# A change to a kernel

A Trainium2 kernel in raw Bass. Each change is traced through the code before it is run; then its result is given, and at the end why.

## The inputs

From the reference program:

~~~python
D_MODEL = 1024
BATCH = 1
SEQ = 512
DEPTH = 2
GRID_W = 64
Q_BLOCK = 128
HEAD_DIM = 64
EPS = 1e-6
A_HEADS = 8
A_KV_HEADS = 2
A_GROUP = A_HEADS // A_KV_HEADS
A_WIDTH = A_HEADS * HEAD_DIM
A_KV_WIDTH = A_KV_HEADS * HEAD_DIM
ROPE_THETA = 10000.0
B_WIDTH = D_MODEL // 2
B_GROUPS = 8
CONV_WIDTH = 31
EVEN_IN = A_WIDTH + 2 * A_KV_WIDTH + 2 * B_WIDTH
EVEN_MIX = A_WIDTH + B_WIDTH
C_HEADS = 8
C_HEAD_DIM = D_MODEL // (2 * C_HEADS)
C_WIDTH = 2 * C_HEADS * C_HEAD_DIM
ODD_IN = 3 * C_WIDTH
REL_BUCKETS = 32
REL_MAX_DIST = 128
MOE_GROUPS = 4
MOE_PER_GROUP = 8
MOE_EXPERTS = MOE_GROUPS * MOE_PER_GROUP
MOE_TOPK = 2
MOE_HIDDEN = 512
MOE_BLOCK = 128
N_EVEN = (DEPTH + 1) // 2
N_ODD = DEPTH // 2
kernel_name = 'hybrid_gqa_conformer_diffattn_hmoe_encoder'
_drawn_inputs = setup_inputs
def setup_inputs(seed: int = 0) -> dict:
    key = jax.random.key(seed)
    ks = jax.random.split(key, 32)
    f32 = jnp.float32
    def nrm(k, shape, scale):
        return jax.random.normal(k, shape, f32) * scale
    def gain(k, shape):
        return 1.0 + 0.02 * jax.random.normal(k, shape, f32)
    D = D_MODEL
    return {
        'x': jax.random.normal(ks[0], (BATCH, SEQ, D), f32),
        'norm_mix': gain(ks[1], (DEPTH, D)),
        'norm_ffn': gain(ks[2], (DEPTH, D)),
        'norm_final': gain(ks[3], (D,)),
        'ev_w_in': nrm(ks[4], (N_EVEN, D, EVEN_IN), D ** -0.5),
        'ev_q_norm': gain(ks[5], (N_EVEN, HEAD_DIM)),
        'ev_k_norm': gain(ks[6], (N_EVEN, HEAD_DIM)),
        'ev_conv_w': nrm(ks[7], (N_EVEN, CONV_WIDTH, B_WIDTH), CONV_WIDTH ** -0.5),
        'ev_conv_b': nrm(ks[8], (N_EVEN, B_WIDTH), 0.02),
        'ev_gn_g': gain(ks[9], (N_EVEN, B_WIDTH)),
        'ev_gn_b': nrm(ks[10], (N_EVEN, B_WIDTH), 0.02),
        'ev_w_out': nrm(ks[11], (N_EVEN, EVEN_MIX, D), EVEN_MIX ** -0.5),
        'od_w_in': nrm(ks[12], (N_ODD, D, ODD_IN), D ** -0.5),
        'od_lam_q1': nrm(ks[13], (N_ODD, C_HEAD_DIM), 0.1),
        'od_lam_k1': nrm(ks[14], (N_ODD, C_HEAD_DIM), 0.1),
        'od_lam_q2': nrm(ks[15], (N_ODD, C_HEAD_DIM), 0.1),
        'od_lam_k2': nrm(ks[16], (N_ODD, C_HEAD_DIM), 0.1),
        'od_subln': gain(ks[17], (N_ODD, 2 * C_HEAD_DIM)),
        'od_w_out': nrm(ks[18], (N_ODD, C_WIDTH, D), C_WIDTH ** -0.5),
        'rel_bias': nrm(ks[19], (REL_BUCKETS, C_HEADS), 0.5),
        'moe_w_group': nrm(ks[20], (DEPTH, D, MOE_GROUPS), D ** -0.5),
        'moe_b_group': nrm(ks[21], (DEPTH, MOE_GROUPS), 0.01),
        'moe_w_expert': nrm(ks[22], (DEPTH, D, MOE_EXPERTS), D ** -0.5),
        'moe_b_expert': nrm(ks[23], (DEPTH, MOE_EXPERTS), 0.01),
        'moe_w1': nrm(ks[24], (DEPTH, MOE_EXPERTS, D, MOE_HIDDEN), D ** -0.5),
        'moe_w3': nrm(ks[25], (DEPTH, MOE_EXPERTS, D, MOE_HIDDEN), D ** -0.5),
        'moe_w2': nrm(ks[26], (DEPTH, MOE_EXPERTS, MOE_HIDDEN, D), MOE_HIDDEN ** -0.5),
    }
def setup_inputs(seed=0):
    import zlib
    import numpy as np
    out = dict(_drawn_inputs(seed))
    spreads = {}
    factors = {'norm_final': 9.07,
     'ev_q_norm': 5.047,
     'ev_k_norm': 4.614,
     'moe_b_group': 15.189,
     'od_subln': 3.725,
     'moe_b_expert': 2.721}
    for name, (base, spread) in spreads.items():
        noise = np.random.default_rng([zlib.crc32(name.encode()), seed]).standard_normal(out[name].shape)
        drawn = base * np.exp(spread * noise) if base else spread * noise
        out[name] = __import__('jax').numpy.asarray(drawn.astype(out[name].dtype))
    for name, factor in factors.items():
        out[name] = (out[name] * factor).astype(out[name].dtype)
    return out
~~~

## The kernel

This version passes the check below. Parts that the changes do not touch are left out, as marked.

~~~python
import math
P = 128
T, D = 512, 1024
TT, KD = T // P, D // P
DEPTH = 2
HD = 64
A_HEADS, A_KV = 8, 2
A_HEADS_PER_KV = A_HEADS // A_KV
CONV_W = 31
C_HEADS = 8
NG, NPG, NE = 4, 8, 32
FH = 512
FK = FH // P
HH = FH // 2
SLOT = 64
NBLK = NE + 2 * T // SLOT
RING = 3
LAM_INIT = 0.8 - 0.6 * math.exp(-0.3 * 1)
NB_L0, NB_L1 = 6, 8
REL = 1024
RB_W = T + 3 * P
# ... lines 22 to 28 stand in the diff
C_W = _at
P_COLS = {}
_at = 0
for _n, _w in (("nmix", 2 * KD), ("nffn", 2 * KD), ("qn", HD), ("kn", HD), ("convw", 4 * CONV_W), ("convb", 4),
               ("gng", 4), ("gnb", 4), ("subln", 1), ("lam", 4 * HD), ("relb", 8),
# ... lines 34 to 37 left out
def build(nc, x, consts, params, bucket, norm_final, ev_w_in, ev_w_out, od_w_in, od_w_out, w1, w3, w2, out):
# ... lines 39 to 43 left out
    ALU, ACT, AX = mybir.AluOpType, mybir.ActivationFunctionType, mybir.AxisListType.X
    ctx = ExitStack()
    with ctx:
        base = (nc.sbuf_base + 127) // 128 * 128
        size_of = {F32: 4, F32R: 4, BF16: 2, I32: 4, U32: 4}
        class Region:
            def __init__(self, at, size):
                self.at, self.end = at, at + size
            def take(self, name, shape, dt=F32):
                n = size_of[dt]
                for s in shape[1:]:
                    n *= s
                n = (n + 31) // 32 * 32
                t = nc.alloc_sbuf_tensor_at(name, shape, dt, offset=self.at)
                self.at += n
                assert self.at <= self.end, name
                return t
        KB = 1024
# ... lines 62 to 66 left out
        ring_at = rows_at + 16 * KB
        tail_at = ring_at + 144 * KB
        tail_size = nc.sbuf_usable_end - tail_at
        X = keep.take("X", [P, TT, D])
# ... lines 71 to 75 left out
        def cst(name):
            a, w = C_COLS[name]
            return CT[:, a:a + w]
# ... lines 79 to 82 left out
        HN = rows.take("HN", [P, TT, D])
        PT = Region(rows_at, 16 * KB).take("PT", [P, 2, TT, T])
# ... lines 85 to 96 left out
        for s in range(RING):
            W13.append(ring.take(f"w13_{s}", [P, 2, KD, FH]))
            W2.append(ring.take(f"w2_{s}", [P, FK, D]))
        hTf = Region(ring_at + 128 * KB, 16 * KB).take("hTf", [P, KD, T])
        YG = Region(ring_at + 96 * KB, 32 * KB).take("YG", [P, 2 * TT, D])
        gfin = Region(ring_at, 4 * KB).take("gfin", [P, D])
        m0 = Region(ring_at + 32 * KB, 112 * KB)
        hi0, lo0 = m0.take("hi0", [P, KD, T], F32R), m0.take("lo0", [P, KD, T], F32R)
# ... lines 105 to 107 left out
        v0 = m0.take("v0", [P, TT, P])
        sg0 = m0.take("sg0", [P, 4, T])
        hpad = m0.take("hpad", [P, 4, T + CONV_W - 1])
        kvT = sg0[:, 0:2, :]
        ctmp = Region(ring_at + 96 * KB, 8 * KB).take("ctmp", [P, 4, T])
# ... lines 113 to 118 stand in the diff
        hi1, lo1 = m1.take("hi1", [P, KD, T], F32R), m1.take("lo1", [P, KD, T], F32R)
        qT1 = m1.take("qT1", [P, 8, T])
        kT1 = m1.take("kT1", [P, 8, T])
        v1 = m1.take("v1", [P, TT, D])
        kz1 = m1.take("kz1", [P, 2, 2, T])
        Wb = m1.take("Wb", [P, 2, RB_W])
        Pm = m1.take("Pm", [P, 2, 2, T])
        osb = m1.take("osb", [P, 3, T])
        tl = Region(tail_at, tail_size)
        bkt = tl.take("bkt", [32, REL])
# ... lines 129 to 134 stand in the diff
        msum = tl.take("msum", [P, 2, T])
        tl = Region(tail_at, tail_size)
        slotsel = tl.take("slotsel", [P, 8, SLOT])
        blksel = tl.take("blksel", [P, 8, NBLK + 1])
        sm = Region(small_at, 8 * KB)
        mx = sm.take("mx", [P, 64])
        nmx = sm.take("nmx", [P, 64])
        ssum = sm.take("ssum", [P, 64])
        rsum = sm.take("rsum", [P, 64])
        ssq = sm.take("ssq", [P, 40])
        gc = sm.take("gc", [P, 2, TT, HD])
        gs = sm.take("gs", [P, 2, TT, HD])
        sm = Region(small_at, 8 * KB)
        logT = sm.take("logT", [NG + NE, T])
        lg = sm.take("lg", [P, TT, NG + NE])
        g8 = sm.take("g8", [P, TT, 8])
        gm = sm.take("gm", [P, TT, 8])
        gi = sm.take("gi", [P, TT, 8], U32)
        em = sm.take("em", [P, TT, 8])
        ei = sm.take("ei", [P, TT, 8], U32)
        r4 = sm.take("r4", [P, 12, TT])
        ohg = sm.take("ohg", [P, TT, NG])
        elw = sm.take("elw", [P, TT, NG, NPG])
        elg = sm.take("elg", [P, TT, NPG])
        eid = sm.take("eid", [P, TT, 2])
        OH = sm.take("OH", [P, TT, 2, NE])
        Mb = sm.take("Mb", [P, TT, NE], BF16)
        sm2 = Region(tail_at + 4 * KB, tail_size - 4 * KB)
        pk = sm2.take("pk", [P, TT, 2, NE])
        keep2 = Region(keep.at, keep.end - keep.at)
# ... lines 165 to 168 left out
        idxI = keep2.take("idxI", [SLOT, NBLK + 1], U32)
        icol = keep2.take("icol", [SLOT, 1], U32)
# ... lines 171 to 174 left out
        nbb = keep2.take("nbb", [NE, P], BF16)
        thrm = keep2.take("thrm", [P, 8, 7])
        B = [ctx.enter_context(nc.psum_tensor(f"bank{i}", [P, 512], F32)) for i in range(8)]
        hn_dram = [nc.dram_tensor(f"hn_dram{l}", (T, D), F32, kind="Internal").ap() for l in range(DEPTH)]
        y_dram = [nc.dram_tensor(f"y_dram{l}", (NBLK * SLOT, D), F32, kind="Internal").ap() for l in range(DEPTH)]
# ... lines 180 to 186 stand in the diff
        s_sq, s_rstd, s_hn, s_htps, s_hi, s_lo = (sem(n) for n in ("s_sq", "s_rstd", "s_hn", "s_htps", "s_hi", "s_lo"))
        s_raw = [sem("s_raw0"), sem("s_raw1")]
# ... lines 189 to 195 stand in the diff
        s_qktr, s_qk = sem("s_qktr"), sem("s_qk")
        s_gmean, s_gcen, s_gsq, s_gvar, s_grs, s_gnr, s_gy = (sem(n) for n in ("s_gmean", "s_gcen", "s_gsq", "s_gvar", "s_grs", "s_gnr", "s_gy"))
        s_s = [sem("s_s0"), sem("s_s1")]
        s_mx = [sem("s_mx0"), sem("s_mx1")]
# ... lines 200 to 208 stand in the diff
        s_ps2, s_kz, s_kzz, s_wb = sem("s_ps2"), sem("s_kz"), sem("s_kzz"), [sem("s_wb0"), sem("s_wb1")]
        s_osb, s_osq, s_ms, s_ors, s_on = (sem(n) for n in ("s_osb", "s_osq", "s_ms", "s_ors", "s_on"))
        s_hfa, s_hfd = sem("s_hfa"), sem("s_hfd")
        s_oln, s_orms = sem("s_oln"), sem("s_orms")
        s_mix = [sem("s_mix0"), sem("s_mix1")]
        def sems2(name):
            return [sem(f"{name}_{l}") for l in range(DEPTH)]
        s_hnst, s_lgps, s_lgT, s_lgtr, s_rt, s_M, s_gexp, s_rank, s_cnt, s_nb, s_bst, s_sel, s_idx, s_tabs = (
            sem(n) for n in ("s_hnst", "s_lgps", "s_lgT", "s_lgtr", "s_rt", "s_M", "s_gexp", "s_rank", "s_cnt", "s_nb", "s_bst",
                             "s_sel", "s_idx", "s_tabs"))
        s_w13 = [[sem(f"s_w13_{l}_{s}") for s in range(RING)] for l in range(DEPTH)]
        s_w2 = [[sem(f"s_w2_{l}_{s}") for s in range(RING)] for l in range(DEPTH)]
# ... lines 221 to 223 left out
        s_yg = [sem(f"s_yg_{j}") for j in range(2 * TT)]
        s_all = sem("s_all")
        s_mo = sems2("s_mo")
        s_out, s_cbf, s_y0 = sem("s_out"), sem("s_cbf"), sem("s_y0")
# ... lines 228 to 246 left out
        def split_hi(act, G, k):
# ... lines 248 to 257 left out
            act.activation(whi[:, u % 4, 0:w], raw[:, c % 2, k % 4, 0:w], ACT.Copy).then_inc(s_uhi, 1)
        def split_lo(dve, G, k):
# ... lines 260 to 263 left out
            dve.tensor_tensor(wlo[:, u % 4, 0:w], raw[:, c % 2, k % 4, 0:w],
                              whi[:, u % 4, 0:w].bitcast(F32), ALU.subtract).then_inc(s_ulo, 1)
        def dense(pe, G, hi, lo, after=None, chunk=None):
# ... lines 267 to 271 left out
            for k in range(KD):
# ... lines 273 to 276 left out
                for a in range(n_banks):
                    b = B[4 * (G % 2) + a][:, :]
                    t = slice(a * P, a * P + P)
                    for n, (wp, xp) in enumerate(((whi, hi), (wlo, hi), (whi, lo))):
# ... lines 281 to 284 left out
                        last = pe.matmul(b, lhsT, rhs, start=(k == 0 and n == 0), stop=(k == KD - 1 and n == 2))
# ... lines 286 to 305 left out
        def _(sp):
            for t in range(TT):
                sp.dma_start(X[:, t, :], x[0, t * P:t * P + P, :]).then_inc(s_x[t], 16)
            sp.dma_start(CT[:, :], consts).then_inc(s_const, 16)
            sp.dma_start(PR[:, :], params).then_inc(s_const, 16)
            load_group(sp, 0)
            sp.dma_start(bkt[:, :], bucket).then_inc(s_bkt, 16)
            load_group(sp, 1)
            sp.wait_ge(s_line, 2)
            sp.dma_start(skew_dram, line[:, :].unsqueeze(1).broadcast_to([8, P, REL])).then_inc(s_line_st, 16)
# ... lines 316 to 324 left out
            for l in range(DEPTH):
# ... lines 326 to 330 left out
                else:
# ... lines 332 to 340 left out
                    for h in range(2, C_HEADS):
                        sp.wait_ge(s_mx[1], 8 * (h - 1))
                        load_bias(sp, h)
                    load_group(sp, NB_L0 + NB_L1 - 1)
                if l == 0:
                    sp.wait_ge(s_cat[0], 8)
                    sp.wait_ge(s_y0, 32)
                else:
                    sp.wait_ge(s_o[1], C_HEADS)
# ... lines 350 to 369 left out
                    load_w2(l, s, e)
                with sp.Fori(1, NE // RING) as i:
                    for s in range(RING):
                        refill(s, sp.snap(i * RING + s))
                for e in range(NE // RING * RING, NE):
# ... lines 375 to 381 stand in the diff
            ident = cst("ident")
            pe.wait_ge(s_const, 32)
            def transposes(i, after=None):
                for k in range(KD):
                    for t in range(TT):
                        if k == 0:
                            pe.wait_ge(s_hn, TT * i + t + 1)
                        last = pe.transpose(B[k][:, t * P:t * P + P], HN[:, t, k * P:k * P + P], ident)
                    last.then_inc(s_htps, 1)
                    if after and k in after:
                        after[k]()
            def mixer0():
                transposes(0)
                pe.wait_ge(s_lo, KD)
                pe.wait_ge(s_bkt, 16)
# ... lines 397 to 399 left out
                def kv_transposes():
                    pe.wait_ge(s_line, 2)
                    for j in range(2):
                        pe.wait_ge(s_kvT, j + 1)
                        for t in range(TT):
                            last = pe.transpose(B[6 + j][:, t * P:t * P + P], kvT[:, j, t * P:t * P + P], ident)
                        last.then_inc(s_kvtr, 1)
                for G in range(4):
                    dense(pe, G, hi0, lo0, {3: kv_transposes} if G == 2 else None)
# ... lines 409 to 411 left out
                for j in range(5):
                    for t in range(TT):
                        last = pe.transpose(B[j][:, t * P:t * P + P], zqk[:, t, j * P:j * P + P], ident)
                    last.then_inc(s_qktr, 1)
                pe.wait_ge(s_qk, 8)
                N = A_HEADS * TT
                for n in range(N + 4):
                    if n < N:
                        h, qt = n // TT, n % TT
                        if n >= 2:
                            pe.wait_ge(s_exp[0], n - 1)
                        pe.matmul(B[n % 2][:, :], qT0[:, h // 2, qt * P:qt * P + P], kz0[:, h // A_HEADS_PER_KV, h % 2, :],
# ... lines 424 to 430 stand in the diff
                            last = pe.transpose(B[2 + m % 2][:, kt * P:kt * P + P], P0[:, m % 3, kt * P:kt * P + P], ident)
# ... lines 432 to 446 stand in the diff
                    else:
                        pe.wait_ge(s_convp, c - DVE_CHUNKS + 1)
                    if c >= 1:
                        pe.wait_ge(s_gcen, c)
                    pe.matmul(B[6][:, :], cst("blk64"), sg0[:, c, :], start=True, stop=True).then_inc(s_gmean, 1)
                def group_variance(c):
# ... lines 453 to 458 stand in the diff
                group_mean(0)
                dense(pe, 4, hi0, lo0, {c: (lambda c=c: group_variance(c)) for c in range(4)}, s_cat[0])
                dense(pe, 5, hi0, lo0)
            def mixer1():
                transposes(2)
# ... lines 464 to 468 left out
                def head_output(h, kts):
                    for kt in kts:
# ... lines 471 to 474 left out
                        last = pe.matmul(B[6][:, :], v1[:, kt, h * P:h * P + P], PT[:, h % 2, kt, :],
                                         start=kt == 0, stop=kt == TT - 1)
                    if kt == TT - 1:
                        last.then_inc(s_o[1], 1)
                def mean_squares(h):
# ... lines 480 to 482 left out
                    pe.matmul(B[7][:, :], cst("mean128"), osq[:, :], start=True, stop=True).then_inc(s_ms, 1)
                N = C_HEADS * TT
                for n in range(N + 4):
                    if n < N:
                        h, qt = n // TT, n % TT
                        if qt == 0:
                            pe.wait_ge(s_kz, 2 * (h + 1))
                        for m in range(2):
                            if n >= 2:
                                pe.wait_ge(s_mx[1], 2 * (n - 2) + m + 1)
                            pe.matmul(B[2 * m + n % 2][:, :], qT1[:, h, qt * P:qt * P + P], kz1[:, h % 2, m, :],
# ... lines 494 to 500 stand in the diff
                            last = pe.transpose(B[4 + m % 2][:, kt * P:kt * P + P], Am[:, m % 2, kt * P:kt * P + P], ident)
                        last.then_inc(s_tr[1], 1)
                    if n >= 7:
                        h, kt = (n - 7) // TT, (n - 7) % TT
# ... lines 505 to 508 left out
                dense(pe, 12, hi1, lo1, {1: lambda: mean_squares(C_HEADS - 1)}, s_cat[1])
                dense(pe, 13, hi1, lo1)
            def router(l):
# ... lines 512 to 519 left out
                for t in range(TT):
                    last = pe.transpose(B[1][:, t * 64:t * 64 + NG + NE], logT[:, t * P:t * P + P], ident[0:NG + NE, 0:NG + NE])
                last.then_inc(s_lgtr, 1)
                pe.wait_ge(s_M, l + 1)
                pe.wait_ge(s_cbf, 3)
                for t in range(TT):
                    for u in range(t + 1):
                        last = pe.matmul(B[2][:, t * NE:t * NE + NE], cbf[:, 0 if u == t else 1, :], Mb[:, u, :],
                                         start=u == 0, stop=u == t)
                last.then_inc(s_rank, 1)
                for t in range(TT):
                    last = pe.matmul(B[3][0:NE, 0:1], Mb[:, t, :], cbf[:, 1, 0:1], start=t == 0, stop=t == TT - 1)
                last.then_inc(s_cnt, 1)
# ... lines 533 to 535 left out
                for j in range(8):
                    last = pe.matmul(B[5][0:SLOT, 0:NBLK + 1], slotsel[:, j, :], blksel[:, j, :], start=j == 0, stop=j == 7)
                last.then_inc(s_idx, 1)
            def experts(l):
                pe.wait_ge(s_tabs, l + 1)
                def row_transposes():
                    pe.transpose(B[0][:, 0:P], xg2[:, 0:P], ident)
                    for k in range(1, KD):
                        last = pe.transpose(B[0][:, k * SLOT:k * SLOT + SLOT], xg[:, k * P:k * P + P], ident[0:SLOT, 0:SLOT])
# ... lines 545 to 549 left out
                def expert(e, s, use):
# ... lines 551 to 553 left out
                    with pe.Fori(b0, b1) as b:
                        pe.wait_ge(s_w13[l][s], 32 * use)
                        pe.wait_ge(s_xT[l], b + 2)
                        for c in range(2):
                            for k in range(KD):
                                for j in range(2):
                                    last = pe.matmul(B[(1, 4)[c]][j * SLOT:j * SLOT + SLOT, 0:HH], xT[:, k, :],
                                                     W13[s][:, j, k, c * HH:c * HH + HH], start=k == 0, stop=k == KD - 1)
                            last.then_inc(s_g1[l], 1)
                        for c in range(2):
# ... lines 564 to 571 left out
                            for k in range(2 * c, 2 * c + 2):
                                for j in range(2):
                                    last = pe.matmul(B[3][j * SLOT:j * SLOT + SLOT, :], hT[:, k, :], W2[s][:, k, j * 512:j * 512 + 512],
# ... lines 575 to 589 left out
        def _(act):
            def rms(i, ready):
# ... lines 592 to 596 left out
                if i == 0:
                    act.wait_ge(s_const, 32)
                act.wait_ge(s_sq, (TT + 1) * i + TT)
                act.activation(stats[:, 4:8], stats[:, 0:4], ACT.Ln, scale=1.0 / D, bias=cst("eps6")).then_inc(s_sq, 1)
# ... lines 601 to 618 left out
            def mixer0():
# ... lines 620 to 622 left out
                for j in range(2):
                    act.wait_ge(s_line_mm, j + 1)
                    act.activation(line[:, j * 512:j * 512 + 512], B[6 + j][0:8, :], ACT.Copy).then_inc(s_line, 1)
# ... lines 626 to 628 left out
                def kv():
                    for a in range(2):
                        act.wait_ge(s_gdone, 4 + 2 * a + 2)
                        act.activation(kvT[:, a, :], B[4 + a][:, :], ACT.Copy).then_inc(s_kvT, 1)
# ... lines 633 to 636 left out
                def head_rstd():
                    act.wait_ge(s_zss, 1)
                    act.activation(ssq[:, :], ssq[:, :], ACT.Ln, scale=1.0 / HD, bias=cst("eps6")).then_inc(s_zsq, 1)
# ... lines 640 to 642 left out
                for j in range(4):
                    act.wait_ge(s_qktr, j + 1)
                    act.activation(qT0[:, j, :], B[j][:, :], ACT.Copy).then_inc(s_qk, 1)
                act.wait_ge(s_qktr, 5)
                act.wait_ge(s_gfree[1], 8)
                def product(i):
                    w, c = pool_taps[i]
                    if i >= 6:
                        act.wait_ge(s_cadd, i - 5)
                    if w == 0:
                        ins = act.activation(sg0[:, c, :], hpad[:, c, 0:T], ACT.Identity, scale=conv_w[:, c, 0:1], bias=par("convb")[:, c:c + 1])
                    else:
# ... lines 655 to 661 stand in the diff
                        act.wait_ge(s_nmx[0], n + 1)
                        if n >= 3:
                            act.wait_ge(s_tr[0], n - 2)
# ... lines 665 to 681 stand in the diff
                    if c >= 2:
                        act.wait_ge(s_gvar, c - 1)
                    act.activation(P0[:, c % 2, :], sg0[:, c, :], ACT.Square).then_inc(s_gsq, 1)
                    act.wait_ge(s_gvar, c + 1)
                    act.activation(hpad[:, c, 0:T], B[7][:, :], ACT.Ln, bias=cst("eps5")).then_inc(s_grs, 1)
# ... lines 687 to 689 left out
                for c in range(4):
# ... lines 691 to 694 left out
                    act.activation(hi0[:, 4 + c, :], hpad[:, c, 0:T], ACT.Copy).then_inc(s_cathi[0], 1)
                splits(4, ks=range(4, KD))
                splits(5)
            def mixer1():
# ... lines 699 to 714 left out
                N = C_HEADS * TT
                for n in range(N + 12):
                    if n >= 11 and n % TT == 3 and n < N + 8:
                        h = (n - 11) // TT
                        if h >= 3:
                            act.wait_ge(s_cat[1], h - 2)
                        act.wait_ge(s_o[1], h + 1)
                        act.activation(osb[:, h % 3, :], B[6][:, :], ACT.Copy).then_inc(s_osb, 1)
                    if n < N:
                        act.wait_ge(s_nmx[1], n + 1)
                        for m in range(2):
                            act.activation(Pm[:, n % 2, m, :], Pm[:, n % 2, m, :], ACT.Exp, bias=nmx[:, 2 * n % 64 + m:2 * n % 64 + m + 1],
                                           accum_out=ssum[:, 2 * n + m:2 * n + m + 1]).then_inc(s_exp[1], 1)
                    m = n - 3
                    if 0 <= m < N:
                        h, qt = m // TT, m % TT
                        act.wait_ge(s_tr[1], m + 1)
                        if h >= 2 and qt == 0:
                            act.wait_ge(s_o[1], h - 1)
                        act.activation(PT[:, h % 2, :, qt * P:qt * P + P], B[4 + m % 2][:, :].rearrange("p (k q) -> p k q", k=TT),
                                       ACT.Copy).then_inc(s_pt[1], 1)
# ... lines 736 to 743 left out
                    if n >= 13 and n % TT == 1:
# ... lines 745 to 748 left out
                        act.activation(msum[:, h % 2, :], B[7][:, :], ACT.Copy).then_inc(s_ors, 1)
# ... lines 750 to 803 left out
        def _(dve):
            dve.wait_ge(s_const, 32)
            lp = par("lam").rearrange("p (j d) -> p j d", j=4)
            for j in range(2):
                dve.tensor_tensor_reduce(out=(ssum, rsum)[j][:, :], in0=lp[:, 2 * j, :], in1=lp[:, 2 * j + 1, :], scale=1.0, scalar=0.0,
                                         op0=ALU.mult, op1=ALU.add, accum_out=lamt[:, j:j + 1]).then_inc(s_lam, 1)
            for j, name in enumerate(("tri", "ones", "triexp")):
                w = C_COLS[name][1]
                dve.tensor_copy(cbf[:, j, 0:w], cst(name)).then_inc(s_cbf, 1)
            def normalise(i):
                dve.wait_ge(s_rstd, i + 1)
                for t in range(TT):
                    dve.tensor_scalar(HN[:, t, :], X[:, t, :], stats[:, 8 + t:9 + t], None, ALU.mult).then_inc(s_hn, 1)
            def mixer_input(i, l, hi, lo):
                for k in range(KD):
                    dve.wait_ge(s_hi, KD * (i // 2) + k + 1)
                    dve.scalar_tensor_tensor(out=lo[:, k, :], in0=B[k][:, :], scalar=par("nmix")[:, l * KD + k:l * KD + k + 1],
                                             in1=hi[:, k, :].bitcast(F32), op0=ALU.mult, op1=ALU.subtract).then_inc(s_lo, 1)
# ... lines 822 to 839 left out
            def mixer0():
# ... lines 841 to 844 left out
                dve.tensor_tensor(lamt[:, 4:5], lamt[:, 2:3], lamt[:, 3:4], ALU.subtract).then_inc(s_lam, 1)
                dve.wait_ge(s_lam, 4)
                dve.tensor_scalar(lamt[:, 5:6], lamt[:, 4:5], LAM_INIT, None, ALU.add).then_inc(s_lam, 1)
                dve.tensor_scalar(lamt[:, 7:8], par("subln"), 1.0 - LAM_INIT, None, ALU.mult).then_inc(s_lam, 1)
                splits(1)
                taps_done = [0]
                def conv(n):
                    for _ in range(n):
# ... lines 853 to 856 left out
                        if i >= DVE_CHUNKS:
                            dve.wait_ge(s_conv, i - DVE_CHUNKS + 1)
                        else:
                            dve.wait_ge(s_gfree[1], 8)
                        if w == 0:
                            ins = dve.tensor_scalar(sg0[:, c, :], hpad[:, c, 0:T], conv_w[:, c, 0:1], par("convb")[:, c:c + 1], ALU.mult, ALU.add)
                        else:
                            ins = dve.scalar_tensor_tensor(out=sg0[:, c, :], in0=hpad[:, c, w:w + T], scalar=conv_w[:, c, w:w + 1],
                                                           in1=sg0[:, c, :], op0=ALU.mult, op1=ALU.add)
                        ins.then_inc(s_conv if w < CONV_W - 1 else s_convd, 1)
# ... lines 867 to 871 left out
                def head_squares():
                    dve.wait_ge(s_zsq, 1)
                    dve.tensor_reduce(ssq[:, :], ropetmp[:, :, :].rearrange("p t (h d) -> p (t h) d", d=HD), AX, ALU.add).then_inc(s_zss, 1)
                def head_scale():
                    dve.wait_ge(s_zrs, 1)
                    z3 = zqk[:, :, :].rearrange("p t (h d) -> p (t h) d", d=HD)
# ... lines 878 to 884 stand in the diff
                        g = gc[:, j, t, :].unsqueeze(1).broadcast_to([P, n, HD])
                        dve.tensor_tensor(v, v, g, ALU.mult).then_inc(s_zn, 1)
                dve.wait_ge(s_zn, 9)
                dve.tensor_tensor(zqk[:, :, :], zqk[:, :, :], ropetmp[:, :, :], ALU.add).then_inc(s_rope, 1)
                dve.wait_ge(s_gfree[0], 8)
                dve.wait_ge(s_zero0, 2)
                evacuate(3, lambda a, b: dve.tensor_tensor(hpad[:, a, 15:15 + T], b[:, :], sg0[:, a, :], ALU.mult))
                dve.wait_ge(s_qktr, 5)
                dve.wait_ge(s_zero0, 1)
                for kv_ in range(A_KV):
# ... lines 895 to 920 stand in the diff
                    dve.wait_ge(s_gmean, c + 1)
                    dve.tensor_tensor(sg0[:, c, :], sg0[:, c, :], B[6][:, :], ALU.subtract).then_inc(s_gcen, 1)
                for c in range(4):
                    dve.wait_ge(s_gnr, 4)
                    dve.tensor_tensor(sg0[:, c, :], sg0[:, c, :], hpad[:, c, 0:T], ALU.mult).then_inc(s_gnr, 1)
                for c in range(4):
                    dve.wait_ge(s_cathi[0], 4 + c + 1)
                    dve.tensor_tensor(lo0[:, 4 + c, :], hpad[:, c, 0:T], hi0[:, 4 + c, :].bitcast(F32), ALU.subtract).then_inc(s_cat[0], 1)
# ... lines 929 to 932 left out
            def mixer1():
# ... lines 934 to 937 left out
                splits(8, lambda: evacuate(7, lambda a, b: dve.tensor_scalar(qT1[:, 4 + a, :], b[:, :], HD ** -0.5, None, ALU.mult)))
# ... lines 939 to 942 left out
                N = C_HEADS * TT
                def difference(m):
                    i = 2 * m
                    dve.wait_ge(s_exp[1], 2 * m + 2)
                    dve.reciprocal(rsum[:, i:i + 2], ssum[:, i:i + 2]).then_inc(s_rs[1], 1)
                    dve.wait_ge(s_rs[1], m + 1)
                    dve.tensor_scalar(Pm[:, m % 2, 1, :], Pm[:, m % 2, 1, :], rsum[:, i + 1:i + 2], lamt[:, 5:6], ALU.mult, ALU.mult
                                      ).then_inc(s_ps2, 1)
                    dve.wait_ge(s_ps2, m + 1)
# ... lines 952 to 958 stand in the diff
                def head_lo(h):
                    dve.wait_ge(s_cathi[1], h + 1)
                    dve.scalar_tensor_tensor(out=lo1[:, h, :], in0=osb[:, h % 3, :], scalar=lamt[:, 7:8], in1=hi1[:, h, :].bitcast(F32),
                                             op0=ALU.mult, op1=ALU.subtract).then_inc(s_cat[1], 1)
                def heads(n):
# ... lines 964 to 968 left out
                            head_lo(h)
                for n in range(N):
                    h, qt = n // TT, n % TT
                    if qt == 0:
                        dve.wait_ge(s_wb[h % 2], 16 * (h // 2 + 1))
# ... lines 974 to 980 stand in the diff
                                                 accum_out=mx[:, 2 * n + m:2 * n + m + 1]).then_inc(s_mx[1], 1)
                    dve.wait_ge(s_mx[1], 2 * n + 2)
                    dve.tensor_scalar(nmx[:, 2 * n:2 * n + 2], mx[:, 2 * n:2 * n + 2], -1.0, None, ALU.mult).then_inc(s_nmx[1], 1)
                    if n >= 1:
                        difference(n - 1)
                    heads(n)
                difference(N - 1)
                for n in range(N, N + 13):
                    if n == N + 4:
# ... lines 990 to 995 left out
            def router(l):
# ... lines 997 to 1038 left out
                dve.tensor_tensor(r4[:, 4, :], em[:, :, 1], em[:, :, 0], ALU.subtract).then_inc(s_rt, 1)
# ... lines 1040 to 1060 left out
                link(dve.tensor_tensor(nbk[:, 1:8], nbk[:, 0:1].broadcast_to([NE, 7]), cst("thr")[0:NE, :], ALU.is_gt))
                link(dve.tensor_reduce(nbk[:, 8:9], nbk[:, 1:8], AX, ALU.add))
                link(dve.tensor_scalar(nbk[:, 9:10], nbk[:, 8:9], 1.0, None, ALU.add))
                dve.tensor_copy(nbb[:, :], nbk[:, 9:10].broadcast_to([NE, P])).then_inc(s_nb, 1)
# ... lines 1065 to 1068 left out
                link(dve.tensor_tensor(thrm[:, :, :], bcast(rk[:, 0, :], 7), cst("thr").unsqueeze(1).broadcast_to([P, 8, 7]), ALU.is_ge))
# ... lines 1070 to 1081 left out
                for t in range(TT):
                    last = dve.tensor_scalar(blksel[:, 2 * t:2 * t + 2, :], blksel[:, 2 * t:2 * t + 2, :], cst("tok")[:, t:t + 1], None, ALU.mult)
                    if t < TT - 1:
                        count(last)
                last.then_inc(s_sel, 1)
                dve.wait_ge(s_idx, l + 1)
                dve.tensor_copy(idxI[:, :], B[5][0:SLOT, 0:NBLK + 1]).then_inc(s_tabs, 1)
# ... lines 1089 to 1093 left out
            def experts(l):
                tot = dve.snap(dve.value_load(blkI[0:1, NE:NE + 1], min_val=NE, max_val=NBLK))
                gain = bcast(par("nffn")[:, l * KD:l * KD + KD], SLOT)
                def rows():
                    dve.tensor_tensor(xT[:, :, :], B[0][:, :].rearrange("p (k s) -> p k s", k=KD), gain, ALU.mult).then_inc(s_xT[l], 1)
                dve.wait_ge(s_xtr[l], 1)
                rows()
                with dve.Fori(0, tot) as b:
                    for c in range(2):
                        dve.wait_ge(s_sg[l], 2 * b + c + 1)
                        dve.tensor_tensor(hh[:, c * HH:c * HH + HH], B[(1, 4)[c]][SLOT:P, 0:HH], sgate[SLOT:P, c * HH:c * HH + HH], ALU.mult
# ... lines 1105 to 1107 left out
            def combine(l):
                for t in range(TT):
                    for j in range(2):
# ... lines 1111 to 1113 left out
                        dve.scalar_tensor_tensor(out=X[:, t, :], in0=YG[:, 2 * t + j, :], scalar=wgt[:, t, j:j + 1], in1=X[:, t, :],
                                                 op0=ALU.mult, op1=ALU.add).then_inc(s_mo[l], 1)
            for l in range(DEPTH):
                (mixer0, mixer1)[l]()
                router(l)
# ... lines 1119 to 1125 stand in the diff
        @block.gpsimd
        def _(pool):
            pool.memset(kz0[:, :, :, :], 0.0).then_inc(s_zero0, 1)
            pool.memset(hpad[:, :, :], 0.0).then_inc(s_zero0, 1)
            pool.memset(zeros[:, :], 0.0).then_inc(s_zero0, 1)
            pool.wait_ge(s_const, 32)
            for j, g in enumerate(("qn", "kn")):
                pool.tensor_tensor(gc[:, j, :, :], cst("ropec").rearrange("p (t d) -> p t d", t=TT),
                                   par(g).unsqueeze(1).broadcast_to([P, TT, HD]), ALU.mult).then_inc(s_tab, 1)
                sv = cst("ropes").rearrange("p (t h two s) -> p t h two s", t=TT, two=2, s=16)
                ov = gs[:, j, :, :].rearrange("p t (h two s) -> p t h two s", two=2, s=16)
# ... lines 1137 to 1145 stand in the diff
                    dst = ropetmp[:, t, a * HD:(a + n) * HD].rearrange("p (h g two s) -> p h g two s", g=2, two=2, s=16)
                    tab = gs[:, j, t, :].rearrange("p (g two s) -> p g two s", two=2, s=16)
                    for o in range(2):
                        last = pool.tensor_tensor(dst[:, :, :, o, :], src[:, :, :, 1 - o, :],
                                                  tab[:, :, o, :].unsqueeze(1).broadcast_to([P, n, 2, 16]), ALU.mult)
            last.then_inc(s_r2, 1)
            pool.wait_ge(s_zero0, 3)
            for l in range(DEPTH):
                pool.dma_start(y_dram[l][NE * SLOT:NBLK * SLOT, :].rearrange("(p a) (h n) -> p (a h) n", p=P, n=T),
                               zeros[:, :].unsqueeze(1).broadcast_to([P, (NBLK - NE) * SLOT // P * D // T, T])).then_inc(s_y0, 16)
            for i, (w, c) in enumerate(pool_taps):
# ... lines 1157 to 1162 left out
                last = w == CONV_W - 1
                pool.tensor_tensor(sg0[:, c, :], sg0[:, c, :], ctmp[:, i % 4, :], ALU.add).then_inc(s_convp if last else s_cadd, 1)
            def experts(l):
# ... lines 1166 to 1179 left out
                pool.tensor_tensor(passed[:, :], CT[:, 0:1], CT[:, 0:1], ALU.mult).then_inc(s_all, 1)
# ... lines 1181 to 1191 left out
            for h in range(C_HEADS):
                if h >= 2:
                    pool.wait_ge(s_s[1], 8 * (h - 1))
                for m in range(2):
                    pool.tensor_copy(kz1[m * HD:m * HD + HD, h % 2, m, :], kT1[m * HD:m * HD + HD, h, :]).then_inc(s_kz, 1)
            experts(1)
def shape_constants():
    import numpy as np
    c = np.zeros((P, C_W), np.float32)
    def put(name, value):
        a, w = C_COLS[name]
        c[:, a:a + w] = value
    p = np.arange(P)
    put("ident", np.eye(P))
    put("blk64", (p[:, None] // 64 == p[None, :] // 64) / 64.0)
    put("mean128", 1.0 / P)
# ... lines 1208 to 1213 stand in the diff
    put("eps6", 1e-6)
    put("eps5", 1e-5)
    tok = np.arange(T)
    inv = 10000.0 ** (-np.arange(16) / 16.0)
    ang = np.concatenate([np.tile((tok // 64)[:, None] * inv, 2), np.tile((tok % 64)[:, None] * inv, 2)], axis=1)
    sign = np.tile(np.repeat([-1.0, 1.0], 16), 2)
    put("ropec", np.cos(ang).reshape(TT, P, HD).transpose(1, 0, 2).reshape(P, -1))
    put("ropes", (np.sin(ang) * sign).reshape(TT, P, HD).transpose(1, 0, 2).reshape(P, -1))
# ... lines 1222 to 1228 left out
def pack_params(d):
    import numpy as np
    pr = np.zeros((P, P_W), np.float32)
    def put(name, value, rows=P):
        a, w = P_COLS[name]
        pr[:rows, a:a + w] = value
# ... lines 1235 to 1265 left out
~~~

## The check

Each version is built for the chip and then run in the instruction-level simulator with its race detector on. The run must end, and the outputs must be finite and agree with the reference within bounds. A version can fail by a data race, a semaphore race, a deadlock, NaN or inf, wrong values, a read of memory that it has not written, or a refusal by the build. The simulator fills memory that was never written with NaN and refuses most reads of bytes that still belong to an earlier tile.

## Change 1, to the kernel above

~~~diff
--- before.py
+++ after.py
@@ -22,7 +22,7 @@
 C_COLS = {}
 _at = 0
 for _n, _w in (("ident", P), ("blk64", P), ("mean128", P), ("tri", P), ("ones", P), ("triexp", NE + 1),
-               ("thr", 7), ("iota", SLOT), ("tok", TT), ("eps6", 1), ("eps5", 1),
+               ("sel2", P), ("thr", 7), ("iota", SLOT), ("tok", TT), ("eps6", 1), ("eps5", 1),
                ("ropec", TT * HD), ("ropes", TT * HD)):
     C_COLS[_n] = (_at, _w)
     _at += _w
@@ -113,6 +113,8 @@
         qT0 = m0.take("qT0", [P, 4, T])
         zeros = m0.take("zeros", [P, T])
         kz0 = m0.take("kz0", [P, A_KV, 2, T])
+        rsT = Region(ring_at + 104 * KB, 2 * KB).take("rsT", [2, T])
+        rbc = Region(ring_at + 106 * KB, 2 * KB).take("rbc", [P, T])
         m1 = Region(ring_at, 144 * KB)
         raw1 = m1.take("raw1", [P, 2, 4, 512])
         whi1, wlo1 = m1.take("whi1", [P, 4, 512], F32R), m1.take("wlo1", [P, 4, 512], F32R)
@@ -129,6 +131,7 @@
         line = tl.take("line", [8, REL])
         tl = Region(tail_at, tail_size)
         P0 = tl.take("P0", [P, 3, T])
+        oc = tl.take("oc", [P, 2, T])
         tl = Region(tail_at, tail_size)
         Am = tl.take("Am", [P, 2, T])
         osq = tl.take("osq", [P, T])
@@ -180,7 +183,7 @@
         skew_dram = nc.dram_tensor("skew_dram", (8, P, REL), F32, kind="Internal").ap()
         def sem(name):
             return ctx.enter_context(nc.semaphore(name))
-        s_const, s_bkt, s_gfin = sem("s_const"), sem("s_bkt"), sem("s_gfin")
+        s_const, s_bkt = sem("s_const"), sem("s_bkt")
         s_x = [sem(f"s_x_{t}") for t in range(TT)]
         s_line_mm, s_line, s_line_st = sem("s_line_mm"), sem("s_line"), sem("s_line_st")
         s_lam = sem("s_lam")
@@ -189,7 +192,7 @@
         s_uhi, s_ulo, s_used = sem("s_uhi"), sem("s_ulo"), sem("s_used")
         s_gdone = sem("s_gdone")
         s_gfree = [sem("s_gfree0"), sem("s_gfree1")]
-        s_tab, s_tab2, s_zero0, s_conv, s_convd = sem("s_tab"), sem("s_tab2"), sem("s_zero0"), sem("s_conv"), sem("s_convd")
+        s_tab, s_zero0, s_conv, s_convd = sem("s_tab"), sem("s_zero0"), sem("s_conv"), sem("s_convd")
         s_kvT, s_kvtr = sem("s_kvT"), sem("s_kvtr")
         s_cprod, s_cadd, s_convp = sem("s_cprod"), sem("s_cadd"), sem("s_convp")
         s_zsq, s_zss, s_zrs, s_zn, s_r2, s_rope = (sem(n) for n in ("s_zsq", "s_zss", "s_zrs", "s_zn", "s_r2", "s_rope"))
@@ -200,9 +203,10 @@
         s_nmx = [sem("s_nmx0"), sem("s_nmx1")]
         s_exp = [sem("s_exp0"), sem("s_exp1")]
         s_rs = [sem("s_rs0"), sem("s_rs1")]
-        s_pn = [sem("s_pn0"), sem("s_pn1")]
+        s_pn1 = sem("s_pn1")
         s_tr = [sem("s_tr0"), sem("s_tr1")]
         s_pt = [sem("s_pt0"), sem("s_pt1")]
+        s_rps, s_rsb, s_oc = (sem(n) for n in ("s_rps", "s_rsb", "s_oc"))
         s_o = [sem("s_o0"), sem("s_o1")]
         s_cathi = [sem("s_cathi0"), sem("s_cathi1")]
         s_cat = [sem("s_cat0"), sem("s_cat1")]
@@ -375,7 +379,7 @@
                     refill(e % RING, e)
             tot = sp.snap(sp.value_load(blkI[0:1, NE:NE + 1], min_val=NE, max_val=NBLK))
             sp.wait_ge(s_g2[1], tot)
-            sp.dma_start(gfin[:, :], norm_final.rearrange("(a d) -> a d", a=1).broadcast_to([P, D])).then_inc(s_gfin, 16)
+            sp.dma_start(gfin[:, :], norm_final.rearrange("(a d) -> a d", a=1).broadcast_to([P, D])).then_inc(s_bkt, 16)
             sp.wait_ge(s_out, 16 * TT)
         @block.tensor
         def _(pe):
@@ -424,7 +428,7 @@
                                   start=True, stop=True).then_inc(s_s[0], 1)
                     m = n - 2
                     if 0 <= m < N:
-                        pe.wait_ge(s_pn[0], m + 1)
+                        pe.wait_ge(s_exp[0], m + 1)
                         if m >= 2:
                             pe.wait_ge(s_pt[0], m - 1)
                         for kt in range(TT):
@@ -432,15 +436,23 @@
                         last.then_inc(s_tr[0], 1)
                     if n >= 4 and (n - 4) % 8 == 7:
                         j = (n - 4) // 8
+                        pe.wait_ge(s_rs[0], j + 1)
+                        if j:
+                            pe.wait_ge(s_rsb, 2 * j - 1)
+                        for qt in range(TT):
+                            last = pe.transpose(B[6][0:2, qt * P:qt * P + P], rsum[:, 8 * j + qt:8 * j + 8:TT], ident)
+                        last.then_inc(s_rps, 1)
                         pe.wait_ge(s_pt[0], 8 * j + 8)
                         if j >= 2:
-                            pe.wait_ge(s_cat[0], j - 1)
+                            pe.wait_ge(s_oc, j - 1)
                         kv = 2 * j // A_HEADS_PER_KV
                         for kt in range(TT):
                             for o in range(2):
                                 last = pe.matmul(B[4 + j % 2][o * HD:o * HD + HD, :], v0[:, kt, kv * HD:kv * HD + HD],
                                                  PT[:, o, kt, :], start=kt == 0, stop=kt == TT - 1)
                         last.then_inc(s_o[0], 1)
+                        pe.wait_ge(s_rsb, 2 * j + 1)
+                        pe.matmul(B[7][:, :], cst("sel2")[0:2, :], rsT[:, :], start=True, stop=True).then_inc(s_rps, 1)
                 def group_mean(c):
                     if c < DVE_CHUNKS:
                         pe.wait_ge(s_convd, c + 1)
@@ -453,6 +465,8 @@
                     pe.wait_ge(s_gsq, c + 1)
                     if c >= 1:
                         pe.wait_ge(s_grs, c)
+                    else:
+                        pe.wait_ge(s_rsb, 8)
                     pe.matmul(B[7][:, :], cst("blk64"), P0[:, c % 2, :], start=True, stop=True).then_inc(s_gvar, 1)
                     if c < 3:
                         group_mean(c + 1)
@@ -494,7 +508,7 @@
                                       start=True, stop=True).then_inc(s_s[1], 1)
                     m = n - 2
                     if 0 <= m < N:
-                        pe.wait_ge(s_pn[1], m + 1)
+                        pe.wait_ge(s_pn1, m + 1)
                         if m >= 2:
                             pe.wait_ge(s_pt[1], m - 1)
                         for kt in range(TT):
@@ -655,7 +669,7 @@
                         ins = act.activation(ctmp[:, i % 4, :], hpad[:, c, w:w + T], ACT.Copy, scale=conv_w[:, c, w:w + 1])
                     ins.then_inc(s_cprod, 1)
                 N = A_HEADS * TT
-                for n in range(N + 3):
+                for n in range(N + 6):
                     for i in range(2 * n, min(2 * n + 2, len(pool_taps))):
                         product(i)
                     if n < N:
@@ -665,17 +679,27 @@
                         act.activation(P0[:, n % 3, :], B[n % 2][:, :], ACT.Exp, scale=HD ** -0.5, bias=nmx[:, n:n + 1],
                                        accum_out=ssum[:, n:n + 1]).then_inc(s_exp[0], 1)
                     m = n - 3
-                    if m >= 0:
+                    if 0 <= m < N:
                         h, qt = m // TT, m % TT
                         act.wait_ge(s_tr[0], m + 1)
                         if h >= 2:
                             act.wait_ge(s_o[0], h // 2)
                         act.activation(PT[:, h % 2, :, qt * P:qt * P + P], B[2 + m % 2][:, :].rearrange("p (k q) -> p k q", k=TT),
                                        ACT.Copy).then_inc(s_pt[0], 1)
-                        if m % 8 == 0 and m > 0 or m == N - 1:
-                            j = (m - 1) // 8
-                            act.wait_ge(s_o[0], j + 1)
-                            act.activation(hi0[:, j, :], B[4 + j % 2][:, :], ACT.Copy).then_inc(s_cathi[0], 1)
+                    if n >= 11 and n % 8 == 3:
+                        j = (n - 11) // 8
+                        act.wait_ge(s_rps, 2 * j + 1)
+                        act.activation(rsT[:, :], B[6][0:2, :], ACT.Copy).then_inc(s_rsb, 1)
+                    if n >= 12 and n % 8 == 4:
+                        j = (n - 12) // 8
+                        act.wait_ge(s_rps, 2 * j + 2)
+                        if j:
+                            act.wait_ge(s_oc, j)
+                        act.activation(rbc[:, :], B[7][:, :], ACT.Copy).then_inc(s_rsb, 1)
+                    if n >= 13 and n % 8 == 5:
+                        j = (n - 13) // 8
+                        act.wait_ge(s_oc, j + 1)
+                        act.activation(hi0[:, j, :], oc[:, j % 2, :], ACT.Copy).then_inc(s_cathi[0], 1)
                 splits(4, ks=range(4))
                 for c in range(4):
                     act.wait_ge(s_gcen, c + 1)
@@ -878,7 +902,7 @@
                     dve.tensor_tensor(z3, z3, bcast(ssq[:, :], HD), ALU.mult).then_inc(s_zn, 1)
                 splits(3, then={1: head_squares, 2: head_scale})
                 dve.wait_ge(s_r2, 1)
-                dve.wait_ge(s_tab, 2)
+                dve.wait_ge(s_tab, 6)
                 for t in range(TT):
                     for j, (a, n) in enumerate(((0, A_HEADS), (A_HEADS, A_KV))):
                         v = rope_in[:, t, a:a + n, :]
@@ -895,26 +919,30 @@
                     for o in range(2):
                         dve.tensor_copy(kz0[o * HD:o * HD + HD, kv_, o, :], B[4][kv_ * HD:kv_ * HD + HD, :]).then_inc(s_qk, 1)
                 N = A_HEADS * TT
-                def normalise_p(m):
-                    dve.wait_ge(s_exp[0], m + 1)
-                    dve.reciprocal(rsum[:, m:m + 1], ssum[:, m:m + 1]).then_inc(s_rs[0], 1)
-                    dve.wait_ge(s_rs[0], m + 1)
-                    dve.tensor_scalar(P0[:, m % 3, :], P0[:, m % 3, :], rsum[:, m:m + 1], None, ALU.mult).then_inc(s_pn[0], 1)
+                def cat_scale(j):
+                    dve.wait_ge(s_rsb, 2 * j + 2)
+                    dve.wait_ge(s_o[0], j + 1)
+                    if j >= 2:
+                        dve.wait_ge(s_cathi[0], j - 1)
+                    dve.tensor_tensor(oc[:, j % 2, :], B[4 + j % 2][:, :], rbc[:, :], ALU.mult).then_inc(s_oc, 1)
                 def cat_lo(j):
                     dve.wait_ge(s_cathi[0], j + 1)
-                    dve.tensor_tensor(lo0[:, j, :], B[4 + j % 2][:, :], hi0[:, j, :].bitcast(F32), ALU.subtract).then_inc(s_cat[0], 1)
-                for n in range(N):
-                    dve.wait_ge(s_s[0], n + 1)
-                    dve.reduce_max(mx[:, n:n + 1], B[n % 2][:, :], AX).then_inc(s_mx[0], 1)
-                    dve.wait_ge(s_mx[0], n + 1)
-                    dve.tensor_scalar(nmx[:, n:n + 1], mx[:, n:n + 1], -HD ** -0.5, None, ALU.mult).then_inc(s_nmx[0], 1)
+                    dve.tensor_tensor(lo0[:, j, :], oc[:, j % 2, :], hi0[:, j, :].bitcast(F32), ALU.subtract).then_inc(s_cat[0], 1)
+                for n in range(N + 7):
+                    if n < N:
+                        dve.wait_ge(s_s[0], n + 1)
+                        dve.reduce_max(mx[:, n:n + 1], B[n % 2][:, :], AX).then_inc(s_mx[0], 1)
+                        dve.wait_ge(s_mx[0], n + 1)
+                        dve.tensor_scalar(nmx[:, n:n + 1], mx[:, n:n + 1], -HD ** -0.5, None, ALU.mult).then_inc(s_nmx[0], 1)
                     conv(2)
-                    if n >= 1:
-                        normalise_p(n - 1)
-                    if n >= 12 and n % 8 == 4:
-                        cat_lo(n // 8 - 1)
-                normalise_p(N - 1)
-                cat_lo(3)
+                    if n >= 8 and n % 8 == 0:
+                        j = n // 8 - 1
+                        dve.wait_ge(s_exp[0], n)
+                        dve.reciprocal(rsum[:, 8 * j:8 * j + 8], ssum[:, 8 * j:8 * j + 8]).then_inc(s_rs[0], 1)
+                    if n >= 13 and n % 8 == 5:
+                        cat_scale((n - 13) // 8)
+                    if n >= 14 and n % 8 == 6:
+                        cat_lo((n - 14) // 8)
                 conv(len(dve_taps))
                 splits(4, ks=range(4))
                 for c in range(4):
@@ -952,7 +980,7 @@
                     if m >= 2:
                         dve.wait_ge(s_tr[1], m - 1)
                     dve.scalar_tensor_tensor(out=Am[:, m % 2, :], in0=Pm[:, m % 2, 0, :], scalar=rsum[:, i:i + 1],
-                                             in1=Pm[:, m % 2, 1, :], op0=ALU.mult, op1=ALU.subtract).then_inc(s_pn[1], 1)
+                                             in1=Pm[:, m % 2, 1, :], op0=ALU.mult, op1=ALU.subtract).then_inc(s_pn1, 1)
                 def head_norm(h):
                     dve.wait_ge(s_orms, h // 2 + 1)
                     dve.tensor_tensor(osb[:, h % 3, :], osb[:, h % 3, :], msum[:, h % 2, :], ALU.mult).then_inc(s_on, 1)
@@ -974,7 +1002,7 @@
                     for m in range(2):
                         dve.wait_ge(s_s[1], 2 * n + m + 1)
                         if n >= 2:
-                            dve.wait_ge(s_pn[1], n - 1)
+                            dve.wait_ge(s_pn1, n - 1)
                         o = (TT - 1 - qt) * P
                         dve.tensor_tensor_reduce(out=Pm[:, n % 2, m, :], in0=B[2 * m + n % 2][:, :], in1=Wb[:, h % 2, o:o + T],
                                                  scale=1.0, scalar=-3.0e38, op0=ALU.add, op1=ALU.max,
@@ -1119,7 +1147,7 @@
                 experts(l)
                 combine(l)
             dve.wait_ge(s_rstd, 5)
-            dve.wait_ge(s_gfin, 16)
+            dve.wait_ge(s_bkt, 32)
             for t in range(TT):
                 dve.scalar_tensor_tensor(out=HN[:, t, :], in0=X[:, t, :], scalar=stats[:, 8 + t:9 + t], in1=gfin[:, :],
                                          op0=ALU.mult, op1=ALU.mult).then_inc(s_hn, 1)
@@ -1137,9 +1165,9 @@
                 gv = swapped_halves(par(g))
                 for o in range(2):
                     pool.tensor_tensor(ov[:, :, :, o, :], sv[:, :, :, o, :], gv[:, :, 1 - o, :].unsqueeze(1).broadcast_to([P, TT, 2, 16]),
-                                       ALU.mult).then_inc(s_tab2, 1)
+                                       ALU.mult).then_inc(s_tab, 1)
             pool.wait_ge(s_zn, 1)
-            pool.wait_ge(s_tab2, 4)
+            pool.wait_ge(s_tab, 6)
             for t in range(TT):
                 for j, (a, n) in enumerate(((0, A_HEADS), (A_HEADS, A_KV))):
                     src = zqk[:, t, a * HD:(a + n) * HD].rearrange("p (h g two s) -> p h g two s", g=2, two=2, s=16)
@@ -1208,6 +1236,7 @@
     put("tri", p[:, None] < p[None, :])
     put("ones", 1.0)
     put("triexp", p[:, None] < np.arange(NE + 1)[None, :])
+    put("sel2", p[:, None] == p[None, :] // 64)
     put("thr", SLOT * (1.0 + np.arange(7)))
     put("iota", np.arange(SLOT))
     put("tok", p[:, None] + P * np.arange(TT)[None, :])
~~~

### Trace

1. Hunks in order.
 - `C_COLS` gains `sel2`, 128 columns.
 - `rsT` [2, T] is placed at ring_at + 104 KB and `rbc` [P, T] at ring_at + 106 KB.
 - The tail gains `oc` [P, 2, T].
 - `s_gfin` folds into `s_bkt`, and `s_tab2` into `s_tab`.
 - `s_pn` becomes `s_pn1`; `s_rps`, `s_rsb`, `s_oc` are new.
 - PE: transposes P0 after exp rather than after normalisation; transposes `rsum` into B[6]; a `sel2` matmul goes into B[7]; a wait precedes group variance 0.
 - ACT: loop to N+6, with copies into `rsT`, `rbc`, `hi0`.
 - DVE: `normalise_p` is removed; a batched reciprocal, `cat_scale` and `cat_lo` on `oc`, loop to N+7.
 - Renamed waits in mixer1, the final norm and Pool; `put("sel2", ...)`.

2. Arithmetic and legality. `rsum[:, 8*j+qt:8*j+8:TT]` for j=0, qt=3 gives columns 3 and 7; for j=3, qt=0 it gives 24 and 28. Those are heads 2j and 2j+1 at one query tile, so each transpose writes [2, 128] into B[6][0:2]. `sel2` row 0 is one in columns 0–63 and row 1 in 64–127. The product is therefore the reciprocal per half of the partitions, matching `B[4 + j % 2][o * HD:o * HD + HD, :]`. `cat_scale` has one PSUM input and one SBUF input, which the Trainium skill allows on VectorE. The scheme is right.

3. Tail space. `P0` is 6 KB and `oc` 4 KB, 10 KB together. The existing `Am` 4 + `osq` 2 + `msum` 4 is also 10 KB in the same region. It fits. The constant table grows 512 bytes; the size of `keep` is in left-out lines.

4. Does the pipeline deadlock? j=0: DVE n=8 waits `s_exp[0]` 8 (ACT n=7) and raises `s_rs` to 1. PE n=11 issues score 11, transposes m=9, waits `s_rs[0]` 1, raises `s_rps` to 1, waits `s_pt[0]` 8 (ACT n=10), issues the output, then waits `s_rsb` 1. ACT n=11 needs `s_nmx` 12, hence score 11, already issued, and `s_tr` 9, also issued. It copies `rsT`; PE then raises `s_rps` to 2. ACT n=12 copies `rbc`, DVE n=13 scales, ACT n=13 writes `hi0`, DVE n=14 writes `lo0`. Middle trip j=2: PE n=27 wants `s_oc` 1, met at DVE n=13. Last, j=3: PE n=35, ACT n=35, 36, 37, DVE n=37, 38; the ranges end at 37 and 38. No cycle.

5. Banks. PE rewrites B[6] for j after `s_rsb` 2j-1, that is after `rsT` of j-1 was read. B[7] for j follows `s_rsb` 2j+1, and ACT raised 2j for the earlier `rbc` read before it. `group_mean(0)` reuses B[6] after PE has already waited `s_rsb` 7; `group_variance(0)` waits 8. B[4 + j % 2] is reused after `s_oc` j-1. All closed.

6. Removed waits. `normalise_p` gated P0 through `s_pn[0]`; transposes now wait `s_exp[0]` m+1, and ACT overwrites slot n % 3 after `s_tr[0]` n-2. `oc` slot reuse waits `s_cathi[0]` j-1, and the `cat_lo` reader is on DVE itself, which waits for its own later `s_mx[0]` increments before it rewrites the slot two trips later. Closed.

7. Merged semaphores. `s_bkt` reaches 16 early; the second 16 comes after `sp.wait_ge(s_g2[1], tot)`, long after PE's wait for 16. `s_tab` collects 2 + 4 = 6 from Pool, and both printed waits ask 6. Closed.

8. Who else owns ring_at + 104..108 KB? `m0` starts at 32 KB and is 112 KB long. `hi0` and `lo0` take 16 KB each, to 64 KB. Three lines are left out, then come `v0` 2 KB, `sg0` 8 KB, `hpad` 8,672 bytes, `qT0` 8 KB, `zeros` 2 KB, `kz0` 8 KB. Let `v0` start at S KB.
 - Upper bound: S + 2 + 8 + 8.47 + 8 + 2 + 8 = S + 36.47 must not pass 144, so S ≤ 107.53.
 - Lower bound: `ctmp` occupies 96–104 KB and is written while `v0`, `sg0`, `hpad`, `qT0` and `kz0` are live. If 64 ≤ S < 104, the block from S would have to skip 8 KB around 96–104, yet the takes are contiguous and only the 2 KB `zeros` can be dead. As the previous kernel passes, S ≥ 104.
 So `v0` [S, S+2] lies with S in 104..107.53, and it must overlap the new 104–108 KB. This holds whatever the left-out lines contain, provided they only take from `m0`.

9. Which of the two does it hit? The left-out takes total S - 64, between 40 and 43.53 KB. A layer-0 `raw` shaped like `raw1` is 16 KB, `whi` and `wlo` 8 KB each, and `zqk` is 10 heads × 64 × 4 tiles × 4 bytes = 10 KB (ssq has 40 columns). The sum is 42 KB, which lands in that interval, so S = 106. Then `rsT` falls on the dead end of `zqk`, and `rbc` covers exactly `v0`. The split of the left-out lines is inferred from shapes, the overlap is not.

10. Is the collision ordered? ACT's `rbc` copy at n=12 waits `s_rps` 2, raised by the B[7] matmul issued after the output matmuls of j=0. The Trainium skill states that matmuls start and complete in program order, so the j=0 reads of `v0` are over. The j=1 output matmuls at PE n=19 wait `s_pt[0]` 16, which ACT raises at n=18, after its n=12 copy. The j=1 `rbc` write waits `s_rps` 4, again after the j=1 reads. With S = 106 each write and read is ordered by a semaphore, so no race arises there. Were S below 106, `rsT` would hit `v0` with only `s_rps` 1 before it, and the j=0 output matmuls could race; step 9 speaks against that.

11. What do j=1..3 compute? `lhsT` is `v0[:, kt, kv * HD:...]`, but those bytes hold reciprocal softmax sums from `rbc`. They are finite and positive, and initialised, so no NaN. Heads 2 to 7 get outputs unrelated to V, feeding `hi0`, `lo0` and `ev_w_out`. The values read were written under another name in raw allocation, not through a tile slot, so a refusal is less likely than a mismatch.

12. Weighing. Waits, banks and arithmetic hold. The fault is `rbc` placed on live `v0`, met from j=1 on every schedule: ordered, finite, wrong. A race is the second possibility, if the hidden offsets differ from step 9. The forecast is wrong values.

Verdict before the run: it gives wrong values (chance of passing: 6 in 100).

### Result

The version read memory that it had not written, or went out of bounds.

~~~text
RuntimeError: Attempt to read data for sbuf tensor v0_79 (id: 37) accessed memory that's potentially conflicting with
  - rbc_87 (line 57, 
~~~

## Trying a fix

Steps 8 and 9 found it: `rbc_87` lies on live `v0_79` (id 37); line 57 and the cut end add nothing. Step 11 wrongly discounted refusal. Both scratch rows need dead bytes: `zeros`, exactly [P, T], is free once its stores complete at `s_y0` 32.

~~~diff
--- before.py
+++ after.py
@@ -114,6 +114,6 @@
         zeros = m0.take("zeros", [P, T])
         kz0 = m0.take("kz0", [P, A_KV, 2, T])
-        rsT = Region(ring_at + 104 * KB, 2 * KB).take("rsT", [2, T])
-        rbc = Region(ring_at + 106 * KB, 2 * KB).take("rbc", [P, T])
+        rsT = zeros[0:2, :]
+        rbc = zeros
         m1 = Region(ring_at, 144 * KB)
         raw1 = m1.take("raw1", [P, 2, 4, 512])
@@ -689,4 +689,5 @@
                     if n >= 11 and n % 8 == 3:
                         j = (n - 11) // 8
+                        act.wait_ge(s_y0, 32)
                         act.wait_ge(s_rps, 2 * j + 1)
                         act.activation(rsT[:, :], B[6][0:2, :], ACT.Copy).then_inc(s_rsb, 1)
~~~

Nothing new covers `v0` any more, and no space is added. Both DMAs behind `s_y0` are issued before Pool's conv loop, so the wait ends. Sharing is ordered: the `rbc` copy waits for the `sel2` matmul through `s_rps`, and the next `rsT` copy follows ACT's wait for `s_oc` j+1. The remaining risk is a hidden use of `zeros`, or a second fault such as `oc` over `line` in the tail; both look unlikely. Chance of passing: 86 in 100.

The patched version passed the check.

The run confirms that the refusal is gone with both buffers on `zeros`; the patched version was not run on a chip. The patch cures the fault. It gives up separate storage for `rsT` and `rbc`, and any overlap of the first `rsT` copy with the `y_dram` stores. That `rsT` had to move too was not shown. That no left-out line uses `zeros` was a guess.

## Why change 1 failed

The rule comes from the check: most reads of bytes under one tensor's name are refused when the bytes were last written as another tensor. Order does not lift it, so the semaphores of step 10 could not help. Before the change `ctmp` ended at ring_at + 104 KB, and nothing else wrote the bytes of `v0` while attention read it.

By the code a chip would be harmed too (not run): with the offset inferred in step 9, heads 2 to 7 would multiply by broadcast reciprocals instead of V.

The trace in hindsight. Steps 8 and 10 reached the deciding facts: the overlap, and the ordered overwrite before the j = 1 read. Step 11 went wrong with "written under another name in raw allocation, not through a tile slot, so a refusal is less likely than a mismatch". It assumed without checking that the rule needs a tile slot. The stated check says the simulator "refuses most reads of bytes that still belong to an earlier tile", and the kernel itself names every `Region` allocation through `nc.alloc_sbuf_tensor_at(name, ...)`. The refusal comes, most likely at the j = 1 matmul, before any output can be compared. Step 12 inherited the wrong outcome.

The race held in reserve, from `rsT` over `v0`, depended on an offset below 106 KB. The failing run reported no race, but the patched version moves `rsT` as well, so its pass does not settle that offset.

To carry over. When a change places a new buffer at a fixed offset inside a region that another allocator fills, list the tensors live there; where one is overwritten and later read under its old name, with no new write under that name in between, expect this checker to refuse most such reads before any values are compared.
